# A change to a kernel

A Trainium2 kernel in raw Bass. Each change is traced through the code before it is run; then its result is given, and at the end why.

## The inputs

From the reference program:

~~~python
D_MODEL = 1024
BATCH = 1
SEQ = 1024
DEPTH = 2
SSD_HEADS = 8
SSD_HEAD_DIM = 64
SSD_GROUPS = 2
SSD_STATE = 128
SSD_CONV = 5
SSD_CHUNK = 128
SSD_INNER = SSD_HEADS * SSD_HEAD_DIM
SSD_XBC = SSD_INNER + 2 * SSD_GROUPS * SSD_STATE
GMLP_GROUPS = 4
GMLP_GROUP_DIM = 64
GMLP_WIDTH = GMLP_GROUPS * GMLP_GROUP_DIM
GMLP_CHUNK = 128
ATTN_HEADS = 4
ATTN_HEAD_DIM = 64
ATTN_WIDTH = ATTN_HEADS * ATTN_HEAD_DIM
ATTN_WINDOWS = (128, 512, 2048)
ATTN_DILATIONS = (1, 4, 16)
REL_BUCKETS = 32
REL_MAX_DISTANCE = 1024
MIX_WIDTH = SSD_INNER + GMLP_WIDTH + ATTN_WIDTH
IN_WIDTHS = (SSD_XBC, SSD_INNER, 2 * SSD_HEADS, GMLP_WIDTH, GMLP_WIDTH, ATTN_WIDTH, ATTN_WIDTH, ATTN_WIDTH)
IN_WIDTH = SSD_XBC + SSD_INNER + 2 * SSD_HEADS + 2 * GMLP_WIDTH + 3 * ATTN_WIDTH
FFN_DIM = 2816
FFN_CONV = 3
NORM_EPS = 1e-6
NEG_INF = -1e30
kernel_name = 'hybrid_ssd_gmlp_dilated_attn_encoder'
_drawn_inputs = setup_inputs
def setup_inputs(seed: int = 0) -> dict:
    key = jax.random.key(seed)
    ks = jax.random.split(key, 24)
    nrm = lambda k, shape, scale: jax.random.normal(k, shape, jnp.float32) * scale
    dt0 = jnp.exp(jax.random.uniform(ks[5], (DEPTH, 2, SSD_HEADS), jnp.float32,
                                     math.log(1e-3), math.log(1e-1)))
    return {
        'x': nrm(ks[0], (BATCH, SEQ, D_MODEL), 1.0),
        'mix_norm_gain': 1.0 + nrm(ks[1], (DEPTH, D_MODEL), 0.02),
        'w_in': nrm(ks[2], (DEPTH, D_MODEL, IN_WIDTH), D_MODEL ** -0.5),
        'ssd_conv_w': nrm(ks[3], (DEPTH, SSD_CONV, SSD_XBC), SSD_CONV ** -0.5),
        'ssd_conv_b': nrm(ks[4], (DEPTH, SSD_XBC), 0.02),
        'ssd_dt_bias': dt0 + jnp.log(-jnp.expm1(-dt0)),
        'ssd_a_log': jnp.log(jax.random.uniform(ks[6], (DEPTH, 2, SSD_HEADS), jnp.float32, 1.0, 16.0)),
        'ssd_d': 1.0 + nrm(ks[7], (DEPTH, SSD_HEADS), 0.02),
        'ssd_out_gain': 1.0 + nrm(ks[8], (DEPTH, SSD_INNER), 0.02),
        'gmlp_v_gain': 1.0 + nrm(ks[9], (DEPTH, GMLP_WIDTH), 0.02),
        'gmlp_w_s': nrm(ks[10], (DEPTH, GMLP_GROUPS, GMLP_CHUNK, GMLP_CHUNK), GMLP_CHUNK ** -0.5),
        'gmlp_b_s': 1.0 + nrm(ks[11], (DEPTH, GMLP_GROUPS, GMLP_CHUNK), 0.02),
        'attn_q_gain': 1.0 + nrm(ks[12], (DEPTH, ATTN_HEAD_DIM), 0.02),
        'attn_k_gain': 1.0 + nrm(ks[13], (DEPTH, ATTN_HEAD_DIM), 0.02),
        'rel_bias_table': nrm(ks[14], (REL_BUCKETS, ATTN_HEADS), 0.2),
        'w_out': nrm(ks[15], (DEPTH, MIX_WIDTH, D_MODEL), MIX_WIDTH ** -0.5),
        'ffn_norm_gain': 1.0 + nrm(ks[16], (DEPTH, D_MODEL), 0.02),
        'ffn_w_up': nrm(ks[17], (DEPTH, D_MODEL, 2 * FFN_DIM), D_MODEL ** -0.5),
        'ffn_conv_w': nrm(ks[18], (DEPTH, FFN_CONV, 2 * FFN_DIM), FFN_CONV ** -0.5),
        'ffn_conv_b': nrm(ks[19], (DEPTH, 2 * FFN_DIM), 0.02),
        'ffn_w_down': nrm(ks[20], (DEPTH, FFN_DIM, D_MODEL), FFN_DIM ** -0.5),
    }
def setup_inputs(seed=0):
    import zlib
    import numpy as np
    out = dict(_drawn_inputs(seed))
    spreads = {}
    factors = {'ssd_d': 7.777,
     'ssd_out_gain': 3.649,
     'gmlp_v_gain': 7.428,
     'gmlp_b_s': 7.479,
     'attn_q_gain': 8.0,
     'attn_k_gain': 8.0,
     'rel_bias_table': 4.821,
     'ffn_norm_gain': 3.344,
     'ffn_conv_b': 3.377}
    for name, (base, spread) in spreads.items():
        noise = np.random.default_rng([zlib.crc32(name.encode()), seed]).standard_normal(out[name].shape)
        drawn = base * np.exp(spread * noise) if base else spread * noise
        out[name] = __import__('jax').numpy.asarray(drawn.astype(out[name].dtype))
    for name, factor in factors.items():
        out[name] = (out[name] * factor).astype(out[name].dtype)
    return out
~~~

## The kernel

This version passes the check below. Parts that the changes do not touch are left out, as marked.

~~~python
import concourse.bass as bass
from concourse import mybir
from contextlib import ExitStack
import numpy as np
F32 = mybir.dt.float32
F32R = mybir.dt.float32r
ALU = mybir.AluOpType
ACT = mybir.ActivationFunctionType
AX = mybir.AxisListType
P = 128
DEPTH, SEQ, DM = 2, 1024, 1024
KT = DM // P
NT = SEQ // P
HALF = 512
HEADS, HD, GROUPS, STATE = 8, 64, 2, 128
INNER = HEADS * HD
XBC_T = (INNER + 2 * GROUPS * STATE) // P
# ... lines 18 to 45 left out
LINKS = NT - 1
SUM_STEPS = NT + LINKS - 1
# ... lines 48 to 87 left out
_PARTS = [("mix_gain", KT), ("ffn_gain", KT), ("conv_w", XBC_T * CONV), ("conv_b", XBC_T),
          ("dt_bias", 16), ("a_log", 16), ("d_skip", HEADS), ("out_gain", INNER), ("v_gain", GW),
# ... lines 90 to 104 left out
def trunk(nc, xT, xtok, wst, params, consts, onehot, lnrow, table, outT):
# ... lines 106 to 114 left out
    with ExitStack() as ctx:
        top = [-(-nc.sbuf_base // 32) * 32]
        def place(name, shape, at=None, dt=F32):
            size = 4 * int(np.prod(shape[1:]))
            if at is None:
                at = top[0]
                top[0] += -(-size // 32) * 32
            return nc.alloc_sbuf_tensor_at(name, shape, dt, offset=at)
# ... lines 123 to 126 left out
        CST = place("CST", [P, 4 * P + 20])
# ... lines 128 to 155 left out
        ident, tri_f, tri_b, ones = (CST[:, i * P:(i + 1) * P] for i in range(4))
# ... lines 157 to 167 left out
        XL = place("XL", [P, KT, SEQ], x_at, F32R)
        KX = place("KX", [P, AH_, SEQ], x_at, F32R)
        QH = place("QH", [P, AH_, SEQ], x_at + 4 * AH_ * SEQ, F32R)
        YT = place("YT", [P, NT, INNER + GW], x_at)
        YA = place("YA", [P, 2, SEQ], x_at + 4 * NT * (INNER + GW))
        u_at = top[0]
        assert u_at + 57376 <= nc.sbuf_top, (u_at + 57376, nc.sbuf_top)
        ACC = place("ACC", [P, SEQ], u_at)
        SQ = place("SQ", [P, 4, HALF], u_at + 4096)
        HF = place("HF", [P, 4, HALF], u_at + 12288)
        RB = place("RB", [P, HALF], u_at + 20480)
        SQV = place("SQV", [P, DM], u_at + 32768)
        ROW = place("ROW", [AH_, 2 * SEQ], u_at + 40992)
        OH = place("OH", [NBUCK, 2 * SEQ], u_at + 49184)
        XTOK = place("XTOK", [P, NT, DM], u_at)
        SQT = place("SQT", [P, 2, DM], u_at + 32768)
        KN = place("KN", [P, NT, AW], u_at)
        QN = place("QN", [P, NT, AW], u_at + 8192)
        VX = place("VX", [P, NT, AH_, 2 * AD], u_at + 16384, F32R)
        JUNK8 = place("JUNK8", [P, NT, AW], u_at + 32768)
        PAD = place("PAD", [P, 2, SEQ + 4], u_at + 32768)
        CV = place("CV", [P, 2, SEQ], u_at + 40992)
        KL = place("KL", [P, 2, SEQ], u_at + 49184, F32R)
        QL = place("QL", [P, 2, SEQ], u_at + 49184, F32R)
        TOE = place("TOE", [P, 2, SEQ], u_at)
        PTX = place("PTX", [P, 2, NT, P], u_at + 8192, F32R)
        LG = place("LG", [P, 2, SEQ], u_at + 32768)
        ST = place("ST", [P, 2, 4, UC], u_at + 40992)
# ... lines 196 to 201 stand in the diff
        CVG = place("CVG", [P, 2, SEQ], u_at)
        CVV = place("CVV", [P, 2, SEQ], u_at + 8192)
        RAWB = place("RAWB", [P, 2, 1024], u_at + 16384)
        TMP = place("TMP", [P, 3, HALF], u_at + 24576)
        QS = place("QS", [P, HALF], u_at + 30720)
        UU = place("UU", [P, HALF], u_at + 32768)
        T2H = place("T2H", [P, 4, HALF], u_at + 34816, F32R)
        T1H = place("T1H", [P, 4, HALF], u_at + 43008, F32R)
        AR = place("AR", [P, 8, 2, HALF], u_at + 24576, F32R)
        ARL = place("ARL", [P, 8, 2, HALF], u_at + 24576)[:, :, 1]
        m_at = [h_at]
        def work(name, shape):
            t = place(name, shape, m_at[0])
            m_at[0] += 4 * int(np.prod(shape[1:]))
            assert m_at[0] <= x_at
# ... lines 217 to 229 stand in the diff
        MHL = place("MHL", [P, 2, 4, P], m_at[0], F32R)
        IDR = place("IDR", [P, P], m_at[0] + 4096, F32R)
        FAR = place("FAR", [P, 2, P], m_at[0] + 4608, F32R)
        SEL = place("SEL", [P, 16], m_at[0] + 5632, F32R)
        GRP = place("GRP", [P, GG], m_at[0] + 5696, F32R)
        BST = place("BST", [P, P], m_at[0] + 5728, F32R)
        assert m_at[0] + 6240 <= x_at, (m_at[0] + 6240 - x_at)
        PS = ctx.enter_context(nc.psum_tensor("PS", [P, 8, HALF], F32))
        def sem(name):
            return ctx.enter_context(nc.semaphore(name))
        raw_full = [sem("raw_full0"), sem("raw_full1")]
        hi_done, w_ready, w_used = sem("hi_done"), sem("w_ready"), sem("w_used")
        cst_in, par_in, row_moved = sem("cst_in"), sem("par_in"), sem("row_moved")
        x_in = [sem(f"x_in{i}") for i in range(6)]
        xsq_act, xsq_dve, dve_step = sem("xsq_act"), sem("xsq_dve"), sem("dve_step")
        xn_act, xn_dve, xt_full = sem("xn_act"), sem("xn_dve"), sem("xt_full")
        row_ps, row_sb = sem("row_ps"), sem("row_sb")
        a_full, a_free, b_full, b_free = sem("a_full"), sem("a_free"), sem("b_full"), sem("b_free")
        sq_ready, sq_used = sem("sq_ready"), sem("sq_used")
        inv_ready, rs_ready, nb_ready, ib_ready = sem("inv_ready"), sem("rs_ready"), sem("nb_ready"), sem("ib_ready")
        hf_ready, hh_ready, h_ready = sem("hf_ready"), sem("hh_ready"), sem("h_ready")
        settled = sem("settled")
        y_out = sem("y_out")
        x_back = [sem("x_back0"), sem("x_back1")]
        wdt_ready, pad_zero = sem("wdt_ready"), sem("pad_zero")
        tap_done, conv_done, silu_done = sem("tap_done"), sem("conv_done"), sem("silu_done")
        xbc_out = [sem("xbc_out0"), sem("xbc_out1")]
        tok_out = [sem("tok_out0"), sem("tok_out1")]
# ... lines 258 to 265 left out
        ra_t_full, ra_bst, ra_xw, ra_s_full, ra_done = (
            sem("ra_t_full"), sem("ra_bst"), sem("ra_xw"), sem("ra_s_full"), sem("ra_done"))
        acst_full, rows_full, far_step = sem("acst_full"), sem("rows_full"), sem("far_step")
        t_full, bst_ready, xs_ready = sem("t_full"), sem("bst_ready"), sem("xs_ready")
# ... lines 270 to 272 left out
        exp_ready, w_masked, yo_full, sf_full = sem("exp_ready"), sem("w_masked"), sem("yo_full"), sem("sf_full")
        xw_ready, yd_full, yz_ready, yss_ready = sem("xw_ready"), sem("yd_full"), sem("yz_ready"), sem("yss_ready")
# ... lines 275 to 299 left out
        def bank(b, n=1):
            return PS[:, b, :] if n == 1 else PS[:, b:b + n, :].rearrange("p a b -> p (a b)")
# ... lines 302 to 322 left out
        def per_head(t, w=HD):
            return t.unsqueeze(2).to_broadcast((P, t.shape[1], w))
        def back(i):
            return XBS[:, i % 4] if i % 4 < 2 else XBR[:, i % 2]
        @block.sync
        def _(sp):
# ... lines 329 to 415 left out
            for l in range(DEPTH):
                if l == 0:
# ... lines 418 to 421 left out
                    for h in range(AH_):
                        sp.dma_start(toe_rows[:, h, :], row_d[h:h + 1, :].to_broadcast((P, 2 * SEQ))
# ... lines 424 to 439 left out
                for i in range(LINKS):
                    if i == 2:
                        sp.wait_ge(lg_ready, (l + 1) * STEPS)
                    if i >= 4:
                        sp.wait_ge(xbs_used, l * (LINKS + NT) + i - 1)
                    sp.dma_start(back(i), xbc_d[NT - 1 - i]).then_inc(xbs_full[i % 4], 16)
                for c in range(NT):
                    sp.wait_ge(xbs_used, l * (LINKS + NT) + (LINKS + 1 + c if c >= 2 else 7 + c))
                    sp.dma_start(XBS[:, c % 2], xbc_d[c]).then_inc(xbs_full[c % 2], 16)
# ... lines 449 to 469 left out
        def _(pool):
# ... lines 471 to 486 left out
                with pool.Fori(first // SLOTS, end // SLOTS) as r:
                    for s in range(SLOTS):
                        split(r * SLOTS + s, s, skipped)
            def combined(l, s):
                n = l * SU + s
                a11, a12, a21, a22 = quarters(s)
                s1, s2, s3 = (TMP[:, i].rearrange("p (k n) -> p k n", k=4) for i in range(3))
                TT = nc.gpsimd.tensor_tensor
                pool.wait_ge(sr_full[s % 2], 16 * (n // 2 + 1))
                TT(s1, a21, a22, ALU.add).then_inc(sa_done, 1)
                pool.wait_ge(sa_done, 4 * n + 1)
                TT(s2, s1, a11, ALU.subtract).then_inc(sa_done, 1)
                TT(s3, a11, a21, ALU.subtract).then_inc(sa_done, 1)
                def low(i, t):
                    pool.wait_ge(sh_done, n * PR + i + 1)
                    return TT(ring(WL, s * PR + i), t, ring(WH, s * PR + i).bitcast(F32), ALU.subtract
                              ).then_inc(sw_ready, 1)
                low(0, a11)
                low(1, s2)
                low(2, s1)
                pool.wait_ge(sw_ready, n * PR + 3)
                TT(s1, a12, s2, ALU.subtract).then_inc(sa_done, 1)
                low(3, s3)
                low(4, a12)
                low(5, s1)
                low(6, a22)
                pool.wait_ge(sw_ready, (n + 1) * PR)
                pool.sem_inc(sr_used, 1)
            def by_head(t):
# ... lines 516 to 523 stand in the diff
                        nc.gpsimd.tensor_tensor(by_head(XW[:]), xs, per_head(WST[:, c, 0:8]), ALU.mult).then_inc(xw_ready, 1)
                    pool.wait_ge(chunk_done, 1 + n)
                    step.then(nc.gpsimd.tensor_tensor(by_head(Y3[:]), xs, per_head(par_("d_skip")), ALU.mult))
                    if c < LINKS:
                        pool.wait_ge(y2_ready, l * LINKS + c + 1)
                        ins = nc.gpsimd.tensor_tensor(Y3[:], Y3[:], Y2[:], ALU.add)
                        if c:
                            step.then(ins)
                    if c:
                        pool.wait_ge(y12_done, 1 + l * LINKS + c)
                        ins = nc.gpsimd.tensor_tensor(Y3[:], Y3[:], Y1[:], ALU.add)
                    ins.then_inc(y3_ready, 1)
            for l in range(DEPTH):
                u0 = l * UNITS
                split_pairs(u0, u0 + IN_U + 1, l)
                split(u0 + IN_U + 1, 0, l)
                scan(l)
                split(u0 + IN_U + 2, 1, l)
                split_pairs(u0 + IN_U + 3, u0 + VIRT - 1, l)
                split(u0 + VIRT - 1, 0, l)
                for s in range(SU):
                    combined(l, s)
                    if s == SU - 2:
                        pool.sem_inc(hi_done, 2)
                        pool.sem_inc(w_ready, 2)
                pool.wait_ge(sp_done, (l * SU + SU - 1) * PR + 3)
                split_pairs(u0 + DN_U, u0 + UNITS, l + 1)
        @block.tensor
        def _(pe):
            def mm3(out, ws, xs, first, last, before=None, onto=False):
                (wh, wl), (xh, xl) = ws, xs
# ... lines 555 to 570 left out
            def norm_back(n, th):
                pe.wait_ge(rs_ready, 4 + 2 * (n - 1) + th + 1)
                for t in range(4):
                    last = nc.tensor.matmul(PS[:, norm_at(n, th), t * P:(t + 1) * P],
                                            IR[:, th, t:t + 1].to_broadcast((P, P)), ident, start=True, stop=True)
# ... lines 576 to 654 left out
            def first_keys_unit():
                def turn(i):
# ... lines 657 to 662 left out
                    for t in range(4):
                        last = nc.tensor.transpose(PS[:, XT_BANK[i % 4], t * P:(t + 1) * P],
                                                   XTOK[:, th * 4 + t, k * P:(k + 1) * P], ident)
# ... lines 666 to 685 left out
            for s in (chunk_done, yss_ready, ra_done, yl_ready, yh_ready,
                      yt_full, act_ready, exp_ready, curf_ready, y12_done,
                      w_masked, ab_full, yd_full, yz_ready):
                pe.sem_inc(s, 1)
            for s in (exp_ready, yz_ready, yd_full, w_masked, yt_full, yl_ready):
                pe.sem_inc(s, 1)
            for l in range(DEPTH):
# ... lines 693 to 703 left out
                def heads_turn(f):
# ... lines 705 to 710 left out
                    for t in range(NT):
                        last = nc.tensor.transpose(
                            PS[:, 6 + t // 4, (t % 4) * P:(t % 4 + 1) * P],
                            (KN, QN)[f // 2][:, t, f % 2 * P:(f % 2 + 1) * P], ident)
# ... lines 715 to 730 left out
                def decays_turn():
                    pe.wait_ge(acs_ready, l + 1)
                    nc.tensor.transpose(PS[:, 4, 0:P], ACS[:].rearrange("p c e -> p (c e)"), ident).then_inc(acst_full, 1)
# ... lines 734 to 754 left out
                def turn(j):
# ... lines 756 to 759 left out
                    for t in range(NT):
                        last = nc.tensor.transpose(PS[:, 4 + t // 4, (t % 4) * P:(t % 4 + 1) * P],
                                                   LG[:, j % 2, t * P:(t + 1) * P], ident)
# ... lines 763 to 778 left out
                    nc.tensor.matmul(PS[:, 7, h * AD:(h + 1) * AD], VS[:], FOLD[:], start=True, stop=True
                                     ).then_inc(fold_done, 1)
                pe.wait_ge(qt_ready, (l + 1) * 2 * AH_)
                pe.wait_ge(kx_in, 32 * (l + 1))
                pe.wait_ge(qx_in, 32 * (l + 1))
                def gates(first, end):
                    for x in range(first, end):
                        j, k = divmod(x, KT)
                        u, t = QKV_U + XBC_U + j // NT, j % NT
                        if k == 0:
                            if t == 0:
                                unit_ready(l, u)
                            bank_ready(a0, A_TOK + j)
                        last = tokens_part(u % SLOTS, t, k, A_BANK[A_TOK + j], t == k == 0)
                        if k == KT - 1:
                            last.then_inc(a_full, 1)
                scores(0)
                gates(0, G_FIRST)
                for j in range(STEPS):
                    gates(G_AT[j], G_AT[j + 1])
                    if j + 1 < STEPS:
                        scores(j + 1)
                    turn(j)
                    if j:
                        values(j - 1)
                    if j >= 2:
                        fold_head(j - 2)
                gates(G_AT[STEPS], STEPS * KT)
                pe.wait_ge(a_full, a0 + A_UP)
# ... lines 808 to 813 stand in the diff
                    last.then_inc(ra_t_full, 1)
                def ra_state(i, first=False):
                    n, par = l * LINKS + i, (i + 1) % 2
                    pe.wait_ge(ra_bst, n + 1)
                    pe.wait_ge(ra_xw, n + 1)
                    if not first:
# ... lines 820 to 826 stand in the diff
                    pe.wait_ge(ldt_ready, l + 1)
                    for part in range(2):
                        for low in range(2):
                            last = nc.tensor.matmul(PS[low * 64:low * 64 + 64, 6, part * P:(part + 1) * P],
                                                    ident[:, part * 64:part * 64 + 64], par_("w_dt"),
                                                    start=True, stop=True, skip_group_check=True)
                        last = nc.tensor.matmul(PS[part * 64:part * 64 + GG, 6, 2 * P:3 * P], par_("b_s"), ident,
                                                start=True, stop=True, skip_group_check=True)
                    last.then_inc(rows_full, 1)
                def tile_in(i):
                    pe.wait_ge(xbs_full[i % 4], 16 * (l * (6, 6, 2, 1)[i % 4] + i // 4 + 1))
                values(STEPS - 1)
                fold_head(STEPS - 2)
                pe.wait_ge(a_free, 4 + a0 + A_UP)
                pe.wait_ge(lg_ready, sb + STEPS)
                tile_in(0)
                ra_turn(0)
                pe.wait_ge(ra_t_full, l * LINKS + 1)
                pe.sem_inc(xbs_used, 1)
                tile_in(1)
                ra_turn(1)
                fold_head(STEPS - 1)
                rows_twice()
                ra_state(0, first=True)
                pe.wait_ge(ra_t_full, l * LINKS + 2)
                pe.sem_inc(xbs_used, 1)
                for i in range(2, LINKS):
                    tile_in(i)
                    ra_turn(i)
# ... lines 856 to 864 stand in the diff
                    last.then_inc(t_full, 1)
                def sums(n, j):
                        g, d = divmod(j, 2)
                        pe.wait_ge(exp_ready, n * 4 + j + 1)
                        nc.tensor.matmul(bank(2 + j % 2), IDR[:, :],
                                         FAR[:, d, :].unsqueeze(1).to_broadcast((P, 4, P)),
                                         start=True, stop=False, skip_group_check=True)
                        part, c = divmod(n % NT, 4)
                        rows = c * 4 + d * 2 + g
                        nc.tensor.matmul(bank(2 + j % 2), SEL[:, rows:rows + 1].to_broadcast((P, P)),
                                         MHL[:, part].rearrange("p h n -> p (h n)"), start=False, stop=True,
                                         skip_group_check=True).then_inc(ab_full, 1)
                def chunk(i2, par, end):
                    c = i2 * 2 + par
                    n = l * NT + c
                    if c:
                        pe.wait_ge(curf_ready, 1 + l * LINKS + c)
                        pe.wait_ge(y12_done, 1 + l * LINKS + c - 1)
                    if not end:
                        pe.wait_ge(y2_ready, l * LINKS + c)
                    for d in range(0 if c else 1, 1 if end else 2):
                        for g in range(GROUPS):
                            cols = slice(g * 256, (g + 1) * 256)
                            st = CURF[:, cols] if d == 0 else BW[:, c + 1, cols]
                            last = nc.tensor.matmul(PS[:, 5 + d, cols], XBS[:, par, 6 + g, :], st,
                                                    start=True, stop=True)
                    last.then_inc(yo_full, 1)
                    sums(n, 2)
                    sums(n, 3)
                    pe.wait_ge(vn_ready, n + 1)
                    for g in range(GG):
                        nc.tensor.matmul(PS[:, 7, g * HD:(g + 1) * HD], par_("w_s", g * P, (g + 1) * P),
                                                ST[:, c // 4, c % 4, g * HD:(g + 1) * HD], start=(g == 0), stop=False,
                                                skip_group_check=True)
                    nc.tensor.matmul(PS[:, 7, 0:GW], BST[0:68], GRP[0:68].unsqueeze(2).to_broadcast((68, GG, HD)),
                                     start=False, stop=True, skip_group_check=True).then_inc(mx_full, 1)
                    pe.wait_ge(yo_full, n + 1)
                    pe.sem_inc(xbs_used, 1)
# ... lines 903 to 929 stand in the diff
                sums(l * NT, 0)
                sums(l * NT, 1)
                pe.wait_ge(ra_done, 1 + (l + 1) * LINKS)
                for c in range(NT):
                    chunk(c // 2, c % 2, c == NT - 1)
                def y_turn(c):
                    n, par = l * NT + c, c % 2
                    pe.wait_ge(yl_ready, 1 + n)
                    for k in (4, 5, 6, 7, 0, 1, 2, 3):
                        if k == 0:
                            pe.wait_ge(yn_ready, n + 1)
                        cols = slice(k * P, (k + 1) * P)
                        tile = YN[:, par, cols] if k < 4 else YT[:, c, cols] if k < 6 else YA[:, k - 6, c * P:(c + 1) * P]
                        last = nc.tensor.transpose(PS[:, 2 * par + k // 4, (k % 4) * P:(k % 4 + 1) * P], tile, ident)
                    last.then_inc(yt_full, 1)
                for c in range(4):
                    y_turn(c)
                n = 2 * l + 1
                for i, (dt, th) in enumerate(W_ORDER):
                    u, ct = divmod(dt, 2)
                    s = (IN_U + u) % SLOTS
                    if (ct, th) == (0, 0):
                        unit_ready(l, IN_U + u)
                    pe.wait_ge(b_free, BF + b0 + i + 1)
                    if i == 0:
                        pe.wait_ge(yh_ready, 1 + l * NT + 4)
                        def low_ready():
                            y_turn(4)
                            pe.wait_ge(yl_ready, 2 + l * NT + 4)
                        columns_tile_late(s, ct, th, 4, low_ready).then_inc(b_full, 1)
                        y_turn(5)
# ... lines 961 to 1060 left out
        def _(act):
# ... lines 1062 to 1077 left out
            def high_norm(n, th, first, end):
                for k in range(first, end):
                    i = (2 * n + th) * KT + k
                    act.wait_ge(hf_ready, i + 1 - 2 * KT)
                    A(HH[:, k, half(th)], X[:, k, half(th)] if n % 2 else HF[:, i % 4, :], ACT.Copy).then_inc(hh_ready, 1)
            def token_out(l, f):
                act.wait_ge(a_full, l * A_FILLS + f + 1)
                m, t = divmod(f, NT)
                if m < 2:
                    A((KN, QN)[m][:, t, :], PS[:, A_BANK[f], 0:AW], ACT.Copy).then_inc(a_free, 1)
                else:
                    A(VX[:, t, :, 0:AD], PS[:, A_BANK[f], 0:AW].rearrange("p (h e) -> p h e", h=AH_), ACT.Copy
                      ).then_inc(vh_ready, 1)
            def first_norm():
# ... lines 1092 to 1101 left out
                def token_scaled(t):
                    act.wait_ge(rs_ready, t // 2 + 1)
                    A(XTOK[:, t], XTOK[:, t], ACT.Copy, scale=IR[:, t // 4, t % 4:t % 4 + 1]).then_inc(xn_act, 1)
                def high_turned(i):
                    th, k = divmod(i, KT)
                    act.wait_ge(xt_full, i + 1)
                    A(HH[:, k, half(th)], bank(XT_BANK[i % 4]), ACT.Copy, scale=par_("mix_gain", k, k + 1)
# ... lines 1109 to 1134 left out
            def mix_norm(n, b_value, high):
# ... lines 1136 to 1138 left out
                A(RB[:], bank(norm_at(n, 0)), ACT.Copy).then_inc(rb_ready, 1)
# ... lines 1140 to 1167 left out
            for l in range(DEPTH):
# ... lines 1169 to 1176 left out
                def heads_high(f):
                    act.wait_ge(qt_full, l * 4 + f + 1)
                    for h in range(f % 2 * 2, f % 2 * 2 + 2):
                        A((KX, QH)[f // 2][own(h), h, :], bank(6, 2)[own(h)], ACT.Copy,
# ... lines 1181 to 1205 left out
                def tap(ti):
                    if ti >= 2:
                        act.wait_ge(conv_done, l * XBC_T + ti - 1)
                    for th in range(2):
                        act.wait_ge(a_full, a0 + A_XBC + 2 * ti + th + 1)
                        A(PAD[:, ti % 2, 2 + th * HALF:2 + (th + 1) * HALF], bank(th), ACT.Copy).then_inc(a_free, 1)
# ... lines 1212 to 1260 left out
                def evac(j):
# ... lines 1262 to 1264 left out
                    A(PTX[:, 0].rearrange("p a b -> p (a b)"), bank(4, 2), ACT.Copy).then_inc(pta_ready, 1)
                def dense_out(j):
# ... lines 1267 to 1272 left out
                    act.wait_ge(a_full, a0 + A_TOK + j + 1)
                    A(ST[:, q % 2, t, :], PS[:, A_BANK[A_TOK + j], 0:UC], ACT.Copy).then_inc(a_free, 1)
                def gate(q):
                    act.wait_ge(a_free, 4 + a0 + A_TOK + 4 * q + 4)
                    A(ST[:, q % 2], ST[:, q % 2], ACT.Silu if q < 4 else ACT.Gelu_apprx_tanh).then_inc(st_done, 1)
                    act.wait_ge(st_done, l * 8 + q + 1)
                    if q < 6:
                        act.dma_start(tok_d[q // 2, :, q % 2 * 4:q % 2 * 4 + 4, :], ST[:, q % 2]
                                      ).then_inc(tok_out[q % 2], 16)
                def gate_square(n):
                    if n:
                        act.wait_ge(gv_done, l * NT + n)
                    A(GSQ[:], ST[:, n // 4, n % 4, :], ACT.Square, accum_out=VSS[:, n:n + 1]).then_inc(gv_done, 1)
                exps(0)
                def gates_out(first, end):
                    for t in gates_done(first, end):
                        dense_out(t)
                gates_out(0, G_FIRST)
                for j in range(STEPS):
                    gates_out(G_AT[j], G_AT[j + 1])
                    if j + 1 < STEPS:
                        exps(j + 1)
                    evac(j)
                    if j == 0:
                        silu_out(7)
                    for t in gates_done(G_AT[j], G_AT[j + 1]):
                        if t % 4 == 3:
                            gate(t // 4)
                gates_out(G_AT[STEPS], STEPS * KT)
# ... lines 1302 to 1308 stand in the diff
                        A(IDR[:], ident, ACT.Copy)
                        A(SEL[:], fours, ACT.Copy)
                        A(GRP[:], fourth, ACT.Copy)
                        act.wait_ge(rows_full, l + 1)
                        for h in range(4):
                            last = A(MHL[:, :, h, :], PS[:, 6, 0:2 * P].rearrange("p (a n) -> p a n", a=2), ACT.Copy,
                                     scale=fourth[:, h:h + 1])
                        act.wait_ge(bst_zero, l + 1)
                        for low in range(2):
                            rows = slice(64 * low, 64 * low + GG)
                            last = A(BST[rows], PS[rows, 6, 2 * P:3 * P], ACT.Copy)
                        last.then_inc(far_step, 1)
                    if 1 <= i <= 4:
                        for t in range(2):
                            gate_square(2 * i - 2 + t)
                    if i == 5:
                        act.wait_ge(inverse_ready, 3 * l + 1)
                        A(VR[:], VSS[:], ACT.Sqrt).then_inc(root_ready, 1)
                        nc.scalar.preload_act_table(ACT.Exp)
                def square_sums(c):
                    act.wait_ge(yz_ready, 2 + l * NT + c + 1)
                    act.wait_ge(yss_ready, 1 + l * NT + c)
                    for g in range(GROUPS):
                        last = A(JUNK[:, g], YT[:, c, g * 256:(g + 1) * 256], ACT.Square,
                                 accum_out=YSS[:, c, g:g + 1])
                    last.then_inc(yss_ready, 1)
                def v_scaled(c):
                    if c % 4 == 0:
                        act.wait_ge(vg_ready, l * 2 + c // 4 + 1)
                    A(ST[:, c // 4, c % 4, :], ST[:, c // 4, c % 4, :], ACT.Copy, scale=VR[:, c:c + 1]
                      ).then_inc(vn_ready, 1)
                act.wait_ge(root_ready, 3 * l + 1)
                act.wait_ge(ldt_ready, l + 1)
                act.wait_ge(far_ready, l + 1)
# ... lines 1343 to 1354 stand in the diff
                        if j == 0:
                            act.wait_ge(yd_full, n + 1)
                        for h in range(4):
                            e = d * 8 + g * 4 + h
                            last = A(SEG[par][:, j, h, :], PS[:, 2 + j % 2, h * P:(h + 1) * P], ACT.Exp,
                                     bias=NACS[:, c, e:e + 1])
                        last.then_inc(exp_ready, 1)
                        if j == 1:
                            v_scaled(c)
                    if c < LINKS:
                        act.wait_ge(yo_full, n + 1)
                        act.wait_ge(chunk_done, 1 + n)
                        for h in range(HEADS):
                            cols = slice(h * HD, (h + 1) * HD)
                            last = A(Y2[:, cols], PS[:, 6, cols], ACT.Copy, scale=EACS[:, c, 8 + h:9 + h])
                        last.then_inc(y2_ready, 1)
                    if c:
                        square_sums(c - 1)
                act.wait_ge(inverse_ready, 3 * l + 2)
                A(YR[:, 0:NT - 1], YSS[:, 0:NT - 1], ACT.Sqrt).then_inc(root_ready, 1)
                act.wait_ge(yz_ready, 2 + (l + 1) * NT)
                for c in range(NT):
                    if c == 2:
                        square_sums(NT - 1)
                    if c == 4:
                        act.wait_ge(inverse_ready, 3 * l + 3)
                        A(YR[:, NT - 1:NT], YSS[:, NT - 1:NT], ACT.Sqrt).then_inc(root_ready, 1)
                    act.wait_ge(yt_full, 2 + l * NT + c + 1)
                    A(HH[:, :, c * P:(c + 1) * P], bank(2 * (c % 2), 2).rearrange("p (k n) -> p k n", k=KT), ACT.Copy
# ... lines 1384 to 1387 left out
                def cast(v, i):
# ... lines 1389 to 1401 left out
                    A(ring(WH, j), (a11, s2, s1, s3, a12, s1, a22)[i], ACT.Copy).then_inc(sh_done, 1)
                def first_copy(v):
# ... lines 1404 to 1406 left out
                    A(QS[:], bank(4 * (v % 2)), ACT.Copy).then_inc(first_copied, 1)
# ... lines 1408 to 1417 left out
                def high(d):
                    act.wait_ge(ar_full[d % 4], 32 * pair_uses(l, d))
                    for i in (2 * d, 2 * d + 1):
                        A(AR[:, RING[i % 8], 0], ARL[:, RING[i % 8]], ACT.Copy).then_inc(f_hi, 1)
                act.wait_ge(tc_done, l * 4 + 3)
                A(T2H[:], quad(X, 0, 0), ACT.Copy).then_inc(th_done, 1)
                A(T1H[:], quad(X, 0, 1), ACT.Copy).then_inc(th_done, 1)
# ... lines 1425 to 1434 left out
                A(quad(HH, 0, 1), quad(X, 1, 1), ACT.Copy).then_inc(th_done, 1)
                cast(STD, 4)
                cast(STD, 5)
                A(quad(HL, 0, 1), quad(X, 1, 0), ACT.Copy).then_inc(th_done, 1)
# ... lines 1439 to 1471 left out
        def _(dve):
# ... lines 1473 to 1603 left out
            for l in range(DEPTH):
# ... lines 1605 to 1633 left out
                for m in range(2):
# ... lines 1635 to 1645 left out
                    TT(q, q, QSS[:, m].unsqueeze(2).to_broadcast((P, NT * AH_, AD)), ALU.mult).then_inc(qn_ready, 1)
# ... lines 1647 to 1670 left out
                STT(DTA[:], DT[:], -1.0, EA[:].unsqueeze(1).to_broadcast((P, NT, 16)), ALU.mult, ALU.mult
# ... lines 1672 to 1718 left out
                def take(i):
# ... lines 1720 to 1724 left out
                    TT(YA[:, :, i * P:(i + 1) * P].rearrange("p f (x e) -> p f x e", x=2),
                       PS[:, 7, 0:AW].rearrange("p (f x e) -> p f x e", f=2, x=2),
                       RC[:].rearrange("p (f x) -> p f x", f=2).unsqueeze(3).to_broadcast((P, 2, 2, AD)), ALU.mult
                       ).then_inc(att_done, 1)
                TT(FOLD[:], ident[:, 0:AD], ident[:, AD:2 * AD], ALU.add)
# ... lines 1730 to 1745 left out
                def by_decay(t, c):
                    return t[:, c, 8:16].unsqueeze(2).to_broadcast((P, HEADS, HD))
                def state_in(i):
                    dve.wait_ge(ra_t_full, l * LINKS + i + 1)
                    par = (i + 1) % 2
                    TT(XWA[:, par].rearrange("p (h e) -> p h e", h=HEADS),
                       bank(3 * par).rearrange("p (h e) -> p h e", h=HEADS), by_decay(WST, NT - 1 - i), ALU.mult
                       ).then_inc(ra_xw, 1)
# ... lines 1754 to 1772 left out
                for i in range(LINKS):
                    n, par, c = l * LINKS + i, (i + 1) % 2, NT - 1 - i
                    if i + 1 < LINKS:
# ... lines 1776 to 1787 left out
                        gate_sums()
                        far()
                for q in range(2):
                    TT(ST[:, q], ST[:, q], par_("v_gain").unsqueeze(1).to_broadcast((P, 4, GW)), ALU.mult
                       ).then_inc(vg_ready, 1)
                def y_inverse(first, end):
                    dve.wait_ge(yss_ready, 1 + l * NT + end)
                    step.then(TS(YSS[:, first:end], YSS[:, first:end], 1.0 / 256, EPS, ALU.mult, ALU.add))
                    nc.vector.reciprocal(YSS[:, first:end], YSS[:, first:end]).then_inc(inverse_ready, 1)
                def normalise(c):
                    if c in (0, NT - 1):
                        dve.wait_ge(root_ready, 3 * l + 2 + c // (NT - 1))
                    dve.wait_ge(yt_full, 1 + l * NT + c)
                    for g in range(GROUPS):
                        cols = slice(g * 256, (g + 1) * 256)
                        ins = STT(YN[:, c % 2, cols], YT[:, c, cols], YR[:, c, g:g + 1],
                                  par_("out_gain", g * 256, (g + 1) * 256), ALU.mult, ALU.mult)
                    ins.then_inc(yn_ready, 1)
                dve.wait_ge(root_ready, 3 * l + 1)
                for i2 in range(NT // 2):
                    for par in range(2):
                        c = i2 * 2 + par
                        n, k = l * NT + c, l * LINKS + c
                        def heads(t, lo):
                            return t[:, c, lo:lo + 8].unsqueeze(2).to_broadcast((P, HEADS, HD))
                        def by_head(t):
                            return t.rearrange("p (h e) -> p h e", h=HEADS)
                        def masked():
                            dve.wait_ge(bst_ready, n + 1)
# ... lines 1817 to 1823 stand in the diff
                            TT(by_head(Y1[:]), by_head(bank(5)), heads(EACS, 0), ALU.mult).then_inc(y12_done, 1)
                        if 0 < c < LINKS:
                            step.then(TT(by_head(CURF[:]), by_head(CURF[:]), heads(CDEC, 0), ALU.mult))
                        if c == LINKS:
                            masked()
                            y_inverse(0, NT - 1)
                        dve.wait_ge(mx_full, n + 1)
                        dve.wait_ge(zg_full[par], 16 * (l * (NT // 2) + i2 + 1))
                        TT(YT[:, c, INNER:INNER + GW], PS[:, 7, 0:GW], ZG[:, par, 2, :], ALU.mult).then_inc(gt_done, 1)
                        if c < LINKS:
                            masked()
                        if c < LINKS:
                            dve.wait_ge(sf_full, k + 1)
                            if c:
                                ins = TT(CURF[:], CURF[:], bank(7), ALU.add)
                            else:
                                ins = nc.vector.tensor_copy(CURF[:], bank(7))
                            ins.then_inc(curf_ready, 1)
                        if c == LINKS:
                            normalise(0)
                            normalise(1)
                        dve.wait_ge(yd_full, 2 + n + 1)
                        dve.wait_ge(y3_ready, n + 1)
                        TT(Y1[:], Y3[:], bank(4), ALU.add).then_inc(chunk_done, 1)
                        dve.wait_ge(chunk_done, 1 + n + 1)
                        TT(YT[:, c, 0:INNER], Y1[:],
                           ZG[:, par, 0:2, :].rearrange("p a b -> p (a b)"), ALU.mult).then_inc(yz_ready, 1)
                        dve.wait_ge(yz_ready, 2 + n + 1)
                        dve.sem_inc(zg_used, 1)
# ... lines 1853 to 1967 left out
def weight_stream(w_in, w_out, w_up, w_down):
# ... lines 1969 to 1973 left out
    for l in range(DEPTH):
        dt0 = XBC_T * P + INNER
        after = dt0 + 16
# ... lines 1977 to 1984 left out
def parameters(i):
# ... lines 1986 to 1989 left out
    dt0 = XBC_T * P + INNER
# ... lines 1991 to 2015 left out
        par=parameters(i), consts=chip_constants(), onehot=onehot, lnrow=lnrow, table=i["rel_bias_table"])
# ... lines 2017 to 2024 left out
~~~

## The check

Each version is built for the chip and then run in the instruction-level simulator with its race detector on. The run must end, and the outputs must be finite and agree with the reference within bounds. A version can fail by a data race, a semaphore race, a deadlock, NaN or inf, wrong values, a read of memory that it has not written, or a refusal by the build. The simulator fills memory that was never written with NaN and refuses most reads of bytes that still belong to an earlier tile. The race detector takes semaphore waits and drains, with what follows from them, as order. Queue order serves between TensorE's matmuls and transposes, except in the row-tile case below; on another engine it does not order a compute instruction's write after an earlier compute instruction's read, whatever the distance. It also counts as data races, when nothing orders them, two engines on one PSUM bank and 32-partition quadrant, reads included; two matmuls from different row tiles of one tiling mode into one bank and quadrant; and two Pool instructions in which different Q7 cores both read or both write the same 16 partitions, the cores being counted from each operand's start partition. A wait on an engine's compute instruction covers its earlier compute instructions. Most reads of SBUF or PSUM bytes last written under another tensor's name are refused, padding included.

## Change 1, to the kernel above

~~~diff
--- before.py
+++ after.py
@@ -196,6 +196,7 @@
         SEG1 = place("SEG1", [P, 4, 4, P], u_at)
         YN = place("YN", [P, 2, INNER], u_at + 20480)
         ZG = place("ZG", [P, 2, 3, UC], u_at + 8192)
+        XSK = place("XSK", [P, NT, INNER], u_at + 24576)
         JUNK = place("JUNK", [P, GROUPS, 256], u_at + 16384)
         XBS = place("XBS", [P, 2, XBC_T, P], u_at + 49184)
         XBR = place("XBR", [P, 2, XBC_T, P], u_at)
@@ -217,13 +218,12 @@
             return t
         BW = work("BW", [P, NT, INNER])
         CURF = work("CURF", [P, INNER])
-        XS = work("XS", [P, 2, INNER])
-        BC = work("BC", [P, 2, GROUPS, P])
+        BK = work("BK", [P, NT, GROUPS * STATE])
+        CB = work("CB", [P, 2, GROUPS, P])
         XW = work("XW", [P, INNER])
         seg_at = m_at[0]
         SEG = [work("SEG0", [P, 4, 4, P]), SEG1]
         XWA = place("XWA", [P, 2, INNER], seg_at)
-        BSTA = place("BSTA", [P, 2, GROUPS * STATE], seg_at + 2 * 4 * INNER)
         Y1 = work("Y1", [P, INNER])
         Y2 = work("Y2", [P, INNER])
         Y3 = work("Y3", [P, INNER])
@@ -516,8 +516,8 @@
                 return t.rearrange("p (h e) -> p h e", h=HEADS)
             def scan(l):
                 for c in range(NT):
-                    n, xs = l * NT + c, by_head(XS[:, c % 2])
-                    pool.wait_ge(xs_ready, n + 1)
+                    n, xs = l * NT + c, by_head(XSK[:, c])
+                    pool.wait_ge(xs_ready, (l + 1) * NT)
                     if c < LINKS:
                         if c:
                             pool.wait_ge(sf_full, l * LINKS + c)
@@ -808,6 +808,8 @@
                 pe.sem_inc(w_used, 1)
                 def ra_turn(i):
                     par = (i + 1) % 2
+                    if i >= 2:
+                        pe.wait_ge(xs_ready, l * NT + i - 1)
                     for j in range(6):
                         last = nc.tensor.transpose(PS[:, 3 * par + j // 4, (j % 4) * P:(j % 4 + 1) * P],
                                                    back(i)[:, j, :], ident)
@@ -820,7 +822,7 @@
                         pe.wait_ge(ra_done, n)
                     for g in range(GROUPS):
                         last = nc.tensor.matmul(PS[:, 2 + 3 * par, g * 256:(g + 1) * 256],
-                                                BSTA[:, par, g * P:(g + 1) * P],
+                                                BK[:, NT - 1 - i, g * P:(g + 1) * P],
                                                 XWA[:, par, g * 256:(g + 1) * 256], start=True, stop=True)
                     last.then_inc(ra_s_full, 1)
                 def rows_twice():
@@ -856,9 +858,12 @@
                     pe.wait_ge(ra_t_full, l * LINKS + i + 1)
                     pe.sem_inc(xbs_used, 1)
                     ra_state(i - 1)
-                def chunk_turn(i2, par):
-                    for j in range(6):
-                        nc.tensor.transpose(PS[:, j // 4, (j % 4) * P:(j % 4 + 1) * P], XBS[:, par, j, :], ident)
+                def chunk_turn(c):
+                    par = c % 2
+                    if c == 0:
+                        pe.wait_ge(xs_ready, l * NT + LINKS - 1)
+                        for j in range(6):
+                            nc.tensor.transpose(PS[:, j // 4, (j % 4) * P:(j % 4 + 1) * P], XBS[:, par, j, :], ident)
                     for g in range(GROUPS):
                         last = nc.tensor.matmul(PS[:, 1, (2 + g) * P:(3 + g) * P], XBS[:, par, 4 + g, :],
                                                 XBS[:, par, 6 + g, :], start=True, stop=True)
@@ -903,27 +908,27 @@
                     if not end:
                         pe.wait_ge(xbs_full[1 - par], 16 * (l * 6 + 2 + i2 + par + 1))
                         pe.wait_ge(bst_ready, n + 1)
-                        chunk_turn(i2, 1 - par)
+                        chunk_turn(c + 1)
                         pe.wait_ge(bst_ready, n + 1)
                         pe.wait_ge(xw_ready, l * LINKS + c + 1)
                         pe.wait_ge(gt_done, n + 1)
                         for g in range(GROUPS):
-                            last = nc.tensor.matmul(PS[:, 7, g * 256:(g + 1) * 256], BC[:, 0, g, :],
+                            last = nc.tensor.matmul(PS[:, 7, g * 256:(g + 1) * 256], BK[:, c, g * P:(g + 1) * P],
                                                     XW[:, g * 256:(g + 1) * 256], start=True, stop=True)
                         last.then_inc(sf_full, 1)
                         sums(n + 1, 0)
                         sums(n + 1, 1)
-                    pe.wait_ge(xs_ready, n + 1)
+                    pe.wait_ge(xs_ready, (l + 1) * NT)
                     pe.wait_ge(chunk_done, 1 + n)
                     for g in range(GROUPS):
                         pe.wait_ge(w_masked, 2 + n * 2 + g + 1)
                         for h in range(4):
                             e = g * 4 + h
                             last = nc.tensor.matmul(PS[:, 4, e * HD:(e + 1) * HD], SEG[par][:, 2 * g, h, :],
-                                                    XS[:, par, e * HD:(e + 1) * HD], start=True, stop=True)
+                                                    XSK[:, c, e * HD:(e + 1) * HD], start=True, stop=True)
                     last.then_inc(yd_full, 1)
                 pe.wait_ge(xbs_full[0], 16 * (l * 6 + 2 + 1))
-                chunk_turn(0, 0)
+                chunk_turn(0)
                 ra_state(LINKS - 1)
                 pe.wait_ge(ra_done, (l + 1) * LINKS)
                 pe.wait_ge(far_ready, l + 1)
@@ -1302,7 +1307,9 @@
                 for i in range(LINKS):
                     n, par = l * LINKS + i, (i + 1) % 2
                     act.wait_ge(ra_t_full, n + 1)
-                    A(BSTA[:, par, :], PS[:, 1 + 3 * par, 0:GROUPS * STATE], ACT.Copy).then_inc(ra_bst, 1)
+                    A(BK[:, NT - 1 - i], PS[:, 1 + 3 * par, 0:GROUPS * STATE], ACT.Copy).then_inc(ra_bst, 1)
+                    act.wait_ge(ra_xw, n + 1)
+                    A(XSK[:, NT - 1 - i], bank(3 * par), ACT.Copy).then_inc(xs_ready, 1)
                     if i == 0:
                         gate(7)
                     if i == 2:
@@ -1343,12 +1350,11 @@
                 for c in range(NT):
                     n, par = l * NT + c, c % 2
                     act.wait_ge(t_full, n + 1)
-                    act.wait_ge(yz_ready, n + 1)
-                    A(XS[:, par], bank(0), ACT.Copy).then_inc(xs_ready, 1)
-                    act.wait_ge(w_masked, 2 + n * 2)
-                    if c:
-                        act.wait_ge(sf_full, l * LINKS + c)
-                    A(BC[:].rearrange("p a g n -> p (a g n)"), bank(1), ACT.Copy).then_inc(bst_ready, 1)
+                    if c == 0:
+                        A(XSK[:, 0], bank(0), ACT.Copy).then_inc(xs_ready, 1)
+                        A(BK[:, 0], PS[:, 1, 0:GROUPS * STATE], ACT.Copy)
+                    act.wait_ge(w_masked, n * 2)
+                    A(CB[:, par].rearrange("p g n -> p (g n)"), PS[:, 1, 2 * P:4 * P], ACT.Copy).then_inc(bst_ready, 1)
                     for j in range(4):
                         g, d = divmod(j, 2)
                         act.wait_ge(ab_full, 1 + n * 4 + j + 1)
@@ -1817,7 +1823,7 @@
                             for g in range(GROUPS):
                                 dve.wait_ge(exp_ready, 2 + n * 4 + 2 * g + 2)
                                 step.then(TT(SEG[par][:, 2 * g], SEG[par][:, 2 * g], SEG[par][:, 2 * g + 1], ALU.add))
-                                TT(SEG[par][:, 2 * g], SEG[par][:, 2 * g], BC[:, 1, g, :].unsqueeze(1).to_broadcast((P, 4, P)),
+                                TT(SEG[par][:, 2 * g], SEG[par][:, 2 * g], CB[:, par, g, :].unsqueeze(1).to_broadcast((P, 4, P)),
                                    ALU.mult).then_inc(w_masked, 1)
                         dve.wait_ge(yo_full, n + 1)
                         if c:
~~~

### Trace

1. Hunks in order.
   - Adds `XSK` [P,8,512] F32 at u_at+24576.
   - Drops `XS`, `BC` and `BSTA` from the work area; adds `BK` [P,8,256] and `CB` [P,2,2,128].
   - Pool `scan`: reads `XSK[:, c]`, waits `xs_ready >= (l+1)*NT`.
   - PE `ra_turn`: for i >= 2, adds a wait on `xs_ready >= l*NT+i-1`.
   - PE `ra_state`: stationary operand becomes `BK[:, NT-1-i]`.
   - PE `chunk_turn(c)`: transposes into banks 0 and 1 only for c == 0, after `xs_ready >= l*NT+6`; the C·B products still go to bank 1.
   - PE `chunk`: reads `BK[:, c]` and `XSK[:, c]`, with new `xs_ready` waits.
   - ACT link loop: writes `BK`, waits `ra_xw`, copies `bank(3*par)` to `XSK`, increments `xs_ready`.
   - ACT chunk loop: copies `XSK[:,0]` and `BK[:,0]` at c == 0, and `CB[:, par]` each c; the waits on `yz_ready` and `sf_full` go, and `w_masked` becomes n*2.
   - DVE `masked`: reads `CB[:, par]`.

2. Space. `XSK` is 8*512*4 = 16384 bytes, u_at+24576 to 40960; `ST` begins at 40992 and `YN` ends at 20480+4096 = 24576. Clear of both. The work area was 16384+2048+4096+2048+2048+8192+6144 = 40960 bytes and becomes 16384+2048+8192+2048+2048+8192+6144 = 45056. With the tail of 6240 it needs 51296 bytes between h_at and x_at. The lines that place both are left out, so the total cannot be compared; two [P,KT,SEQ] operands, if both stand there, would be 65536 bytes.

3. Does the first `XSK` write hit live `LG` or `VX`? i=0 writes `XSK[:,7]`, bytes 38912..40960, inside `LG`; i=3 writes 32768..34816; i=4 writes 30720..32768, inside `VX` (16384..32768). ACT first waits `ra_t_full >= n+1`. PE issues that turn after `values(STEPS - 1)`, the last reader of `VX`, and after `pe.wait_ge(lg_ready, sb + STEPS)`. A wait on a PE instruction covers its earlier ones, so the PE reads are behind it. `LG` accesses by other engines feed `turn(j)`, as far as the lines are printed.

4. Late side of `XSK`. `TMP` at 24576 is written by Pool in `combined`, after splits of the later weight units, whose ring waits are left out. `HH` writes over `BK` and `CB` sit behind `act.wait_ge(yz_ready, 2 + (l + 1) * NT)`; DVE's last multiply followed `yd_full` and `y3_ready` of chunk 7. That covers PE's and Pool's last reads there.

5. Counts of `xs_ready`. Seven increments in the link loop and one at c == 0 give 8 = NT per layer. Pool and PE waiting for (l+1)*NT get every row of `XSK`. Rows written: 7,6,...,1 by i=0..6, then 0. `BK` likewise, and `BK[:,0]` is covered by the `bst_ready` increment on the following ACT instruction, which PE awaits as `bst_ready >= n+1`.

6. Can PE overwrite bank 3*par before ACT copies it, within the link loop? i=2 (par 1, banks 3 and 4) waits `xs_ready >= 1`, the copy of i=0. i=3 waits 2, the copy of i=1 from bank 0. i=6 waits 5, the copy of i=4 from bank 3. Each is exact.

7. ACT and DVE both read `bank(3*par)`: DVE in `state_in(i)`, ACT in the new copy. Reads against reads on one bank and quadrant collide, as the Trainium skill's PSUM page says. `act.wait_ge(ra_xw, n + 1)` stands between them, and it names DVE's multiply for this very i. Ordered.

8. `chunk_turn(0)` writes banks 0 and 1. The last link user of them is i=5 (par 0), whose copy is the sixth. The wait `l*NT + LINKS - 1` = 6 matches it.

9. That leaves i=6: par = 7%2 = 1, so ACT runs `A(XSK[:, 1], bank(3), ACT.Copy)` and makes `xs_ready` l*NT+7. Who writes bank 3 next? `sums(l*NT, 1)` does, since it targets `bank(2 + j % 2)` = bank 3. What orders it behind the copy? PE's path in layer 0 after `chunk_turn(0)`:
   - `ra_state(6)`: `ra_bst >= 7` comes from the `BK` copy, which is before the `XSK` copy on ACT; `ra_xw >= 7` comes from DVE, the same event that releases ACT's copy. It writes bank 2+3 = 5.
   - `ra_done >= 7`: PE seeded it with 1, so six DVE links suffice.
   - `far_ready >= 1`.
   - `sums(0,0)`: `exp_ready >= 1`; `sums(0,1)`: `exp_ready >= 2`. PE seeded `exp_ready` with 2, so both pass at once.

   No `xs_ready` value above 6 is awaited on this path.

10. Could `far_ready` or `ra_done` carry the order indirectly, since part of DVE's loop is left out? DVE would have to wait for an ACT increment issued at or after the i=6 copy. The copy's own increment is `xs_ready`, and the printed changes add no DVE wait on it. After it, the ACT loop body for i=6 enters none of the branches i==0, i==2, 1<=i<=4, i==5. ACT then waits `root_ready`, `ldt_ready` and `far_ready >= l+1` before anything else signals. A `far_ready` that depended on a later ACT signal would be a deadlock. So the only possible carrier is the seventh `xs_ready`, which PE does not await until `chunk(0)`.

11. Earlier, bank 3 at i=6 had only DVE's read, closed by `ra_xw >= 7` in `ra_state(6)`. The new ACT read starts exactly when that same semaphore rises, while PE goes on through two state matmuls and `sums(0,0)` towards bank 3. Nothing makes either side first. In layer 1, `exp_ready >= 34` is met by the 2 seeds and layer 0's 32 increments, so the gap repeats.

12. The chunk loop. Bank 1 for c+1 is written after PE's `bst_ready >= n+1`, following the `CB` copy. Reuse of `CB[:, par]` at n needs both masks of n-2: 2+2(n-2)+2 = 2n, the awaited value. `SEG[par]` reuse: `yd_full >= n+1` with 2 seeds means chunk n-2 is finished. The dropped `yz_ready` wait guarded `XS`, and the dropped `sf_full` wait guarded the single `BC`; neither buffer is reused now.

13. Circular waits? `ra_turn(2)` needs the i=0 copy, which needs `ra_xw` 1, available from turn 0 alone. `rows_full` is signalled after turn 1, before ACT needs it at i==2. `chunk_turn(0)` needs the i=5 copy, which precedes ACT's wait on `inverse_ready`. No cycle appears in the printed lines.

14. Weighing. The space total cannot be settled and shows no sign of overflow. The bank 3 conflict is an absence of order on every schedule: ACT reads all 128 partitions of bank 3 while `sums(l*NT, 1)` writes them. It comes first in layer 0, at the start of the forward scan. If the matmul really landed first, row 1 of `XSK` would be wrong too, but the unordered pair is reported ahead of any comparison. The forecast is a data race on PSUM.

Verdict before the run: it fails with a data race (chance of passing: 6 in 100).

### Result

The version failed with a data race.

~~~text
PsumBankConflict: PSUM bank conflict (core 0): PE WRITE(PS) and the earlier Activation READ(PS) both use PSUM bank 3, partitions 0-31, and nothing orders them: the earlier instruction is Activation instruction #264 and engine PE is only synchronized with Activation instructions through #263.
Prior Instruction I-17599 : ACT Activation wait:S[ra_xw]>=7 out=[dt.float32@XSK_114_set+512:[[4096, 128], [1, 512]]] in=[dt.float32@PS_set+1536:[[4096, 128], [1, 512]], 0, 1, 0] func=ActivationFunctionType.Copy  update:S[xs_ready]++1
Current Instruction I-5600 :  PE Matmult wait:S[exp_ready]>=2 out=[dt.float32@PS_set+1536:[[4096, 128], [1, 512]]] in=[dt.float32r@FAR_140_set+128:[[256, 128], [0, 4], [1, 128]], dt.float32r@IDR_139_set:[[128, 128], [1, 128]]] start_tensor_calc=True stop_tensor_calc=False tile_size=(128, 128) tile_position=(0, 0) 
~~~

## Trying a fix

Step 9 found this fault: Activation instruction #264 is the link i=6 `XSK[:, 1]` copy, released by `ra_xw` >= 7, while PE's `sums(l * NT, 1)` writes bank 3 after `exp_ready` >= 2, synchronized only through #263. PE needs the seventh `xs_ready` of each layer before that matmul.

~~~diff
--- before.py
+++ after.py
@@ -934,4 +934,5 @@
                 pe.wait_ge(far_ready, l + 1)
                 sums(l * NT, 0)
+                pe.wait_ge(xs_ready, l * NT + LINKS)
                 sums(l * NT, 1)
                 pe.wait_ge(ra_done, 1 + (l + 1) * LINKS)
~~~

The seventh increment of `xs_ready` in each layer comes from the copy out of bank 3, so the first write of `sums(l * NT, 1)` now follows that read. The copy needs only `ra_turn(6)` and DVE's multiply, both available before this wait, so no cycle arises. The eighth increment follows the counted ones on ACT. The other bank handovers count out; the work-area total passed the build, and hidden trouble could remain in left-out lines or later reuse of `XSK`. Chance of passing: 86 in 100.

The patched version passed the check.

The run confirms the patch under the check, with the work area, the later users of `XSK` and layer 1 included; the patched version was not run on a chip. It cures the fault and gives up only the overlap of the last copy with `sums(l * NT, 1)` and the PE work queued behind it. Raising the wait in `chunk_turn(0)` to `LINKS` would order the pair too, but it was not run: that wait stands before `ra_state(LINKS - 1)`, and whether DVE can raise the `inverse_ready` that ACT awaits at i=5 without that state product rests on left-out lines. "needs only `ra_turn(6)` and DVE's multiply": the copy also follows ACT's earlier waits, `inverse_ready` at i=5 among them.

## Why change 1 failed

The rule is the check's, and it rests on the Trainium skill's PSUM page: two engines on one bank and quadrant need an order. Before the change only DVE read this bank in the link loop, closed by `ra_xw`; ACT read the neighbouring bank, closed by `ra_bst`. A chip would be exposed too: that page reports an error status and wrong read data when such accesses overlap. Whether these two overlap on a chip is not run.

The trace in hindsight. Steps 9 to 11 decided it, and they hold. The recount agrees: bytes 45056 and 51296, `xs_ready` 1, 2, 5 and 6 for the earlier turns, and `exp_ready` 34 in layer 1. The space total in step 2 rested on left-out placements; the built program settles it. Step 4 rested on left-out ring waits and on the place of `HH`, and looked only at `TMP` among the later tenants of the bytes of `XSK`. Step 10 inferred the unseen `far_ready` chain, and the message bears it out. The pass of the patched version settles the remaining doubts for the check.

To carry over. When a second engine gains a read of a rotating PSUM bank, follow each bank to its next writer beyond the loop: waits placed on the loop's turns leave the last trip's read open when the next phase reuses that bank.
